# A change to a kernel

A Trainium2 kernel in Tile. Each change is traced through the code before it is run; then its result is given, and at the end why.

## The inputs

From the reference program:

~~~python
D_MODEL = 1024
BATCH = 1
SEQ = 128
DEPTH = 1
DEC_BATCH = 1
DEC_SEQ = 1024
PAST_LEN = 128
GRID_W = 64
N_HEADS_A = 8
DK_A = 64
DV_A = 2 * DK_A
E_A = N_HEADS_A * DV_A
N_HEADS_R = 8
DK_R = 64
DV_R = 2 * DK_R
E_R = N_HEADS_R * DV_R
CHUNK = 128
Q_BLOCK = 128
ROPE_BASE = 10000.0
QA_W = N_HEADS_A * 2 * DK_A
KA_W = N_HEADS_A * 2 * DK_A
VA_W = E_A
ZA_W = E_A
QR_W = N_HEADS_R * DK_R
KR_W = N_HEADS_R * DK_R
VR_W = E_R
ZR_W = E_R
IN_W = QA_W + KA_W + VA_W + ZA_W + QR_W + KR_W + VR_W + ZR_W
IN_SPLITS = (QA_W, QA_W + KA_W, QA_W + KA_W + VA_W, QA_W + KA_W + VA_W + ZA_W,
             QA_W + KA_W + VA_W + ZA_W + QR_W, QA_W + KA_W + VA_W + ZA_W + QR_W + KR_W,
             QA_W + KA_W + VA_W + ZA_W + QR_W + KR_W + VR_W)
DEEPNORM_ALPHA = (2.0 * DEPTH) ** 0.25
DEEPNORM_BETA = (8.0 * DEPTH) ** -0.25
MOD_EPS = 1e-6
LN_EPS = 1e-5
kernel_name = "diff_retention_adaln_prefix_step"
F32 = jnp.float32
_first_inputs = setup_inputs
~~~

The reference program's inputs, by name, type and shape:

~~~text
x_prompt: float32 [1, 128, 1024]
x_sample: float32 [1, 1024, 1024]
cache_attn_k: float32 [1, 1, 128, 8, 128]
cache_attn_v: float32 [1, 1, 128, 8, 128]
state_ret_fwd: float32 [1, 1, 8, 64, 128]
state_ret_bwd: float32 [1, 1, 8, 64, 128]
c: float32 [1, 1024]
c_ctx: float32 [1024]
w_mod: float32 [1, 1024, 3072]
b_mod: float32 [1, 3072]
w_in: float32 [1, 1024, 7168]
lam_params: float32 [1, 4, 64]
subln_g: float32 [1, 128]
ret_decay: float32 [1, 2, 8]
ret_gn_g: float32 [1, 1024]
w_pa: float32 [1, 1024, 1024]
w_pr: float32 [1, 1024, 1024]
w_gate: float32 [1, 1024, 2048]
b_gate: float32 [1, 2048]
w_out: float32 [1, 1024, 1024]
ln_g: float32 [1, 1024]
ln_b: float32 [1, 1024]
~~~

## The kernel

This version passes the check below. Parts that the changes do not touch are left out, as marked.

~~~python
import heapq
import math
from contextlib import ExitStack
import numpy as np
import concourse.bass as bass
import concourse.tile as tile
from concourse import mybir
from concourse._compat import with_exitstack
F32 = mybir.dt.float32
F32R = mybir.dt.float32r
AF = mybir.ActivationFunctionType
ALU = mybir.AluOpType
AX = mybir.AxisListType
PSUM = bass.MemoryType.PSUM
P = 128
D = 1024
KT = D // P
NL = 1024
NT = NL + P
NTILE = NT // P
NH = 8
CW = 384
NC = NT // CW
GRID_W = 64
ROPE_BASE = 10000.0
LAM_INIT = 0.8 - 0.6 * math.exp(-0.3 * 0)
ALPHA = 2.0 ** 0.25
MOD_EPS = 1e-6
LN_EPS = 1e-5
LATE_V = 4
SWAP = [i ^ 1 for i in range(32)]
class Sched:
    LAG = 0.2
    def __init__(self):
        self.t = 0.0
        self.e = {"act": 0.0, "dve": 0.0, "pool": 0.0}
        self.held = {"dve": [], "pool": []}
        self.q = []
        self.n = 0
        self.banks = {}
        self.pend = {}
        self.ready = {}
    def op(self, eng, cost, after=None, port=False):
# ... lines 44 to 57 left out
    def later(self, at, fn, tag=None):
        h = [fn]
        heapq.heappush(self.q, (at, self.n, h))
        self.n += 1
        if tag is not None:
            self.pend.setdefault(tag, []).append(h)
    @staticmethod
    def call(h):
        if h:
            h.pop()()
    def guard(self, tag, bufs):
        h = self.pend.get(tag, [])
        while len(h) >= bufs:
            self.call(h.pop(0))
    def due(self):
        while self.q and self.q[0][0] <= self.t:
            self.call(heapq.heappop(self.q)[2])
    def flush(self):
        while self.q:
            t, _, h = heapq.heappop(self.q)
            if h:
                self.t = max(self.t, t)
                self.call(h)
    def bank(self, tag):
        tok = [None]
        self.banks.setdefault(tag, []).append(tok)
        return tok
    def room(self, tag, bufs):
        h = self.banks.get(tag, [])
        if len(h) < bufs:
            return 0.0
        tok = h[-bufs]
        return lambda: tok[0]
    def spawn(self, gen):
        self.live.insert(0, gen)
    def run(self, streams, until):
        live = self.live = list(streams)
# ... lines 95 to 113 left out
def hybrid_step(ctx: ExitStack, tc: tile.TileContext, I: dict, O: dict):
# ... lines 115 to 117 left out
    def mm(out, lhsT, rhs, start, stop):
        n = rhs.free_size()
        sch.t += max(n / 2400 + 0.013, 0.11) if lhsT.dtype == F32R else max(n / 600 + 0.01, 0.22)
        nc.tensor.matmul(out, lhsT=lhsT, rhs=rhs, start=start, stop=stop)
    def tpose(out, in_):
        sch.t += 0.11
        nc.tensor.transpose(out, in_, ident)
    def act(out, in_, func=AF.Copy, after=None, **kw):
        nc.scalar.activation(out, in_, func, **kw)
        extra = sum(not isinstance(v, (int, float)) for v in kw.values())
        return sch.op("act", 0.06 + out.free_size() / 1200 + 0.09 * extra, after)
    def in_sbuf(*aps):
        return all(a.tensor.space != PSUM for a in aps)
    def v_tt(out, a, b, op, after=None):
        nc.vector.tensor_tensor(out, a, b, op=op)
        return sch.op("dve", 0.07 + out.free_size() / 960, after, in_sbuf(a, b))
    def v_ts(out, a, s1, s2, op0, op1=None, after=None, fast=False):
        kw = {} if op1 is None else {"op1": op1}
        nc.vector.tensor_scalar(out, a, s1, s2, op0=op0, **kw)
        return sch.op("dve", 0.12 + out.free_size() / (1920 if fast else 960), after, in_sbuf(out, a))
    def v_stt(out, a, s, b, op0, op1, after=None, **kw):
        nc.vector.scalar_tensor_tensor(out, a, s, b, op0=op0, op1=op1, **kw)
        return sch.op("dve", 0.12 + a.free_size() / 960, after, in_sbuf(a, b))
    def v_recip(out, a, after=None):
        nc.vector.reciprocal(out, a)
        return sch.op("dve", 0.07 + out.free_size() * 0.00625, after)
    def v_bn(out, a, after=None):
        nc.vector.bn_stats(out, a)
        return sch.op("dve", 0.07 + a.free_size() / 960, after)
    def p_tt(out, a, b, op, after=None):
        nc.gpsimd.tensor_tensor(out, a, b, op=op)
        return sch.op("pool", 0.2 + out.free_size() * (0.17 if op == ALU.pow else 0.00205), after, True)
    def p_ts(out, a, s1, op0, after=None):
        nc.gpsimd.tensor_scalar(out, a, s1, None, op0=op0)
        return sch.op("pool", 0.2 + out.free_size() * 0.0013, after, True)
    def hi_of(out, src, after=None):
        return act(out, src, after=after)
    def lo_of(eng, out, src, hi, after=None):
        return (v_tt if eng == "v" else p_tt)(out, src, hi.bitcast(F32), ALU.subtract, after)
    def rstd_of(out, var, eps, after=None):
        f = p_ts(out, var, eps, ALU.add, after)
        return p_tt(out, out, mhalf[:, 0:out.free_size()], ALU.pow, f)
    def dma(out, in_):
        nc.sync.dma_start(out=out, in_=in_)
# ... lines 162 to 172 left out
    const = ctx.enter_context(tc.tile_pool(name="const", bufs=1))
    big = ctx.enter_context(tc.tile_pool(name="big", bufs=1))
    wp = ctx.enter_context(tc.tile_pool(name="wp", bufs=2))
    pz = ctx.enter_context(tc.tile_pool(name="pz", bufs=1))
    PS = {}
    def psum_pool(es, tag, bufs):
        pool = es.enter_context(tc.tile_pool(name="ps_" + tag, bufs=bufs, space=PSUM, reuse_waits="tile"))
        PS[tag] = (pool, bufs)
        sch.banks.pop(tag, None)
    def room(tag):
        return sch.room(tag, PS[tag][1])
    def psum(tag, shape=(P, 512)):
        return PS[tag][0].tile(list(shape), F32, tag=tag, name=tag), sch.bank(tag)
    def psum_now(tag):
        t, tok = psum(tag)
        tok[0] = 0.0
        return t
    psum_pool(ctx, "dn", 2)
    Y = big.tile([P, 2, KT, NT], F32R, name="Y")
    ident = const.tile([P, P], F32, name="ident")
    ones = const.tile([P, 2], F32, name="ones")
    mhalf = const.tile([P, 16], F32, name="mhalf")
    bg = const.tile([P, 16], F32, name="bg")
    bm = const.tile([P, 24], F32, name="bm")
    subg = const.tile([P, 1], F32, name="subg")
    gng = const.tile([P, NH], F32, name="gng")
    nlam = const.tile([P, 1], F32, name="nlam")
    class Job:
        def __init__(self, kind, srcs, rhs, evac, gate=None, pool2=None, pre=None, need=None):
            self.kind, self.srcs, self.rhs, self.evac = kind, srcs, rhs, evac
            self.gate, self.pool2, self.pre = gate, pool2, pre
            self.raw, self.hi, self.lo = [], [], []
            self.ready = 0.0
            self.need = need
        def load(self):
            for s in self.srcs:
                r = wp.tile([P, 1024], F32, tag="raw", name="raw", bufs=3)
                dma(r, s)
                self.raw.append(r)
        def split_hi(self, i=0):
            self.hi.append((self.pool2 if i else wp).tile([P, 1024], F32R, tag="whi", name="whi"))
            self.ready = hi_of(self.hi[i], self.raw[i])
        def split_lo(self, eng="p", i=0):
            self.lo.append((self.pool2 if i else wp).tile([P, 1024], F32R, tag="wlo", name="wlo"))
            self.ready = lo_of(eng, self.lo[i], self.raw[i], self.hi[i], self.ready)
        def split(self, eng="p"):
            for i in range(len(self.raw)):
                self.split_hi(i)
                self.split_lo(eng, i)
        def views(self):
            n = KT if self.kind == "W" else 4
            return [[t.rearrange("p (k c) -> p k c", k=n) for t in x] for x in (self.hi, self.lo)]
        def k_step(self, ps, hi, lo, k, cs):
            mm(ps, hi[0][:, k, :], self.rhs(k)[:, 0, cs], k == 0, False)
            mm(ps, hi[0][:, k, :], self.rhs(k)[:, 1, cs], False, False)
            mm(ps, lo[0][:, k, :], self.rhs(k)[:, 0, cs], False, k == KT - 1)
        def run(self):
            yield self.ready
            hi, lo = self.views()
            if self.kind == "W":
                for c in range(NC):
                    cs = slice(c * CW, (c + 1) * CW)
                    yield room("dn")
                    if self.pre is not None:
                        self.pre(c)
                    ps, tok = psum("dn")
                    for k in range(KT):
                        if self.need is not None and c == 0:
                            yield self.need(k)
                        self.k_step(ps[:, :CW], hi, lo, k, cs)
# ... lines 243 to 246 left out
            else:
                for i in range(NTILE):
                    ts = slice(i * P, (i + 1) * P)
                    yield room("dn")
                    ps, tok = psum("dn")
                    for k in range(KT):
                        h, l = hi[k // 4][:, k % 4, :], lo[k // 4][:, k % 4, :]
# ... lines 254 to 256 left out
                        mm(ps[:, :256], r[:, 1, ts], h, False, k == KT - 1)
                        if k % 2 and k < KT - 1:
                            yield 0
                    tok[0] = self.evac(i, ps[:, :256])
                    yield 0
    def dense(nxt, mark):
        cur = nxt()
        cur.load()
        yield 0
        cur.split("v")
        ahead = nxt()
        ahead.load()
        yield 0
        while cur is not None:
            if ahead is not None:
                ahead.split()
            after = nxt() if ahead is not None else None
            if after is not None:
                after.load()
            if cur.gate is not None:
                yield cur.gate
            yield from cur.run()
            cur, ahead = ahead, after
        done[mark] = True
    def y_of(k):
        return Y[:, :, k, :]
    def load_decays(dec, kx, lp):
        rd = I["ret_decay"]
        dma(dec[:, 0:16], rd.rearrange("d h -> (d h)").partition_broadcast(P))
        rp = rd.rearrange("d (q two) -> two d q", two=2)
        for r in range(2):
            dst = dec[r * 64:(r + 1) * 64, 16:24].rearrange("p (d q) -> p d q", d=2)
            dma(dst, rp[r].partition_broadcast(64))
            dma(dec[r * 64:(r + 1) * 64, 24:32], rd[r].partition_broadcast(64))
        dma(kx, I["ret_kexp"])
        dma(lp, I["lam_params"].partition_broadcast(P))
    def phase_h(first, load_decays, decays_y):
        es = ExitStack()
        p0 = es.enter_context(tc.tile_pool(name="p0", bufs=1, reuse_waits="tile"))
        with es:
            xnT = p0.tile([P, KT, NT], F32, name="xnT")
            cond = p0.tile([P, KT, 2], F32, name="cond")
            sc = p0.tile([P, KT, 2], F32, name="sc")
            sh = p0.tile([P, KT, 2], F32, name="sh")
            m1 = p0.tile([P, KT, 2], F32, name="m1")
            def p0x(name):
                return p0.tile([P, D], F32, tag="xt", name=name, bufs=6)
            xt, wm = [], {}
            def load_x(i):
                if i in (6, 7):
                    t = pz.tile([P, NT], F32, tag="o_sb", name="xt", bufs=2)[:, :D]
                elif i == 8:
                    t = wp.tile([P, 1024], F32, tag="raw", name="raw", bufs=3)
                else:
                    t = p0x("xt")
                dma(t, I["x"][i])
                xt.append(t)
            def load_shift(j):
                t = wm["shift", j] = p0x("wm")
                dma(t, I["w_shift"][j])
            GS = ((0, 4), (0, 2), (2, 6))
            def load_wk(g, k):
                a, b = GS[g]
                n = 8 // (b - a)
                t = p0x("wk") if k == 6 or g == 1 else p0.tile([P, D], F32, tag="wk", name="wk", bufs=3)
                t = t.rearrange("p (k c) -> p k c", k=n)
                dma(t, I["w_scale_k" if g else "w_mod01"][k:k + n, :, a * P:b * P].rearrange("k p c -> p k c"))
                for i in range(n):
                    wm[g, k + i] = t[:, i, :]
# ... lines 326 to 335 left out
            junk = p0.tile([P, D], mybir.dt.bfloat16, name="junk")
            nc.gpsimd.memset(ones, 1.0 / P)
            nc.gpsimd.memset(mhalf, -0.5)
            act(sc, cond, AF.Tanh, scale=0.5)
            v_stt(sc, sc, 1.0, cond, ALU.add, ALU.mult)
            v_ts(sc, sc, 0.5, None, ALU.mult)
            nrm = {}
            def stats(i):
                st = p0.tile([P, 2, 6], F32, tag="st", name="st", bufs=2)
                for g in range(2):
                    v_bn(st[:, g, :], xt[i][:, g * 512:(g + 1) * 512])
                mv = p0.tile([P, 2], F32, tag="mv", name="mv", bufs=4)
                nc.vector.bn_aggr(mv, st)
                rs = p0.tile([P, 2], F32, tag="rs", name="rs", bufs=4)
                rstd_of(rs[:, 0:1], mv[:, 1:2], MOD_EPS)
                nrm[i] = (mv, rs)
            scb = []
            def cond_rows(r):
                scb.append(p0.tile([P, D], F32, name=f"scb{r}"))
                for g in range(2):
                    ps = psum_now("a")
                    for k in range(4):
                        mm(ps[:, k * P:(k + 1) * P], sc[:, 4 * g + k, r:r + 1].to_broadcast([P, P]), ident, True, True)
                    act(scb[r][:, g * 512:(g + 1) * 512], ps)
            def by_rows(j):
                for r in range(2):
                    v_stt(junk, wm["shift", j], 1.0, scb[r], ALU.mult, ALU.mult, accum_out=sh[:, j, r:r + 1])
                v_ts(sh[:, j, :], sh[:, j, :], bm[:, j:j + 1], None, ALU.add)
            scale_ps = {}
            def scale_k(g, k):
                n = (GS[g][1] - GS[g][0]) * P
                if k == 0:
                    scale_ps[g] = psum_now("tp" if g else "dn")
                mm(scale_ps[g][0:2, :n], sc[:, k, :], wm[g, k], k == 0, k == KT - 1)
            def scale_cols(g):
                n = GS[g][1] - GS[g][0]
                rows = p0.tile([2, 512], F32, tag="rows", name="rows")
                act(rows[:, :n * P], scale_ps[g][0:2, :n * P])
                tp = psum_now("tp")
                for j in range(n):
                    nc.tensor.transpose(tp[:, 2 * j:2 * j + 2], rows[:, j * P:(j + 1) * P], ident[0:2, 0:2])
                    sch.t += 0.107
                for j0, dst, a, m, one in (((0, m1, 0, 2, 1.0), (2, sh, 0, 2, 0.0)), ((0, m1, 2, 2, 1.0),),
                                           ((0, m1, 4, 4, 1.0),))[g]:
                    c0 = 8 + a if one else a
                    v_stt(dst[:, a:a + m, :], tp[:, 2 * j0:2 * (j0 + m)].rearrange("p (j r) -> p j r", r=2), one,
                          bm[:, c0:c0 + m].rearrange("p (j o) -> p j o", o=1).to_broadcast([P, m, 2]),
                          ALU.add, ALU.add)
            def normalise(i):
                mv, rs = nrm.pop(i)
                if by[i] == "a":
                    v_stt(rs[:, 1:2], mv[:, 0:1], -1.0, rs[:, 0:1], ALU.mult, ALU.mult)
                    act(xt[i], xt[i], AF.Identity, scale=rs[:, 0:1], bias=rs[:, 1:2])
                else:
                    v_ts(xt[i], xt[i], mv[:, 0:1], rs[:, 0:1], ALU.subtract, ALU.mult, fast=True)
# ... lines 391 to 396 left out
            for i in range(NTILE):
# ... lines 398 to 401 left out
                for g in range(2):
                    tp = psum_now("tp")
                    for k in range(4):
                        kk = g * 4 + k
# ... lines 406 to 408 left out
                for k in ((), (0, 1), (2,), (3,), (4,), (5,), (6, 7), (), ())[i]:
                    scale_k(0, k)
                if i >= 6:
                    (lambda: first[0].split_hi(), lambda: scale_cols(0), lambda: None)[i - 6]()
                if i == 7:
                    first[1].split_hi()
                if i == 2:
                    first[0].load()
                    first[1].load()
                    load_shift(2)
                    load_wk(1, 0)
# ... lines 420 to 423 left out
            def mod(j):
                hf = pz.tile([P, NT], F32, tag="o_sb", name="hf", bufs=2)
                def affine(c0, c1, r):
                    x, m, b = xnT[:, j, c0:c1], m1[:, j, r:r + 1], sh[:, j, r:r + 1]
                    if j:
                        act(hf[:, c0:c1], x, AF.Identity, scale=m, bias=b)
                    else:
                        v_ts(hf[:, c0:c1], x, m, b, ALU.mult, ALU.add, fast=True)
                if j:
                    affine(0, NL, 0)
                    affine(NL, NT, 1)
                    hi_of(Y[:, 0, j, :], hf)
                else:
                    affine(0, CW, 0)
                    affine(CW, 2 * CW, 0)
                    first[0].split_lo("v")
                    affine(2 * CW, NL, 0)
                    affine(NL, NT, 1)
                    for c in range(NC):
                        hi_of(Y[:, 0, j, c * CW:(c + 1) * CW], hf[:, c * CW:(c + 1) * CW])
                    first[1].split_lo("v")
                if 2 <= j < KT - 2:
                    by_rows(j + 2)
                lo_of("v", Y[:, 1, j, :], hf, Y[:, 0, j, :])
                if j < 2:
                    by_rows(j + 2)
                if j in (0, 2):
                    load_shift(2 * j + 4 - j)
                    load_shift(2 * j + 5 - j)
                if j == 2:
                    load_decays()
            mod(0)
            acc = [[psum_now(("dn", "dn", "a", "a", "a", "a")[3 * n + c]) for c in range(NC)] for n in range(2)]
            vw = [j.views() for j in first]
            def k_part(n, k, part):
                hi, lo = vw[n]
                for c in range(NC):
                    ps, cs = acc[n][c][:, :CW], slice(c * CW, (c + 1) * CW)
                    if part == 0:
                        mm(ps, hi[0][:, k, :], Y[:, 0, k, cs], k == 0, False)
                    elif part == 1:
                        mm(ps, lo[0][:, k, :], Y[:, 0, k, cs], False, False)
                    else:
                        mm(ps, hi[0][:, k, :], Y[:, 1, k, cs], False, k == KT - 1)
            for k in range(KT - 2):
                mod(k + 1)
                for part in range(3):
                    for n in range(2):
                        k_part(n, k, part)
                        if (k, part, n) in ((0, 1, 0), (2, 0, 1)):
                            scale_cols(1 + k // 2)
                    if part == 0 and k < 2:
                        for q in range(KT):
                            scale_k(k + 1, q)
# ... lines 478 to 481 left out
        def last_parts(n):
            for k in (KT - 2, KT - 1):
                for part in range(3):
                    k_part(n, k, part)
            for c in range(NC):
                first[n].evac(c, acc[n][c][:, :CW])
        return last_parts
    def v_job(p, pool2):
        def evac(i, ps):
            hh = pz.tile([P, CW], F32R, tag="goh", name="vh", bufs=2)[:, :256].rearrange("p (h d) -> p h d", h=2)
            ll = pz.tile([P, CW], F32R, tag="gol", name="vl", bufs=2)[:, :256].rearrange("p (h d) -> p h d", h=2)
# ... lines 493 to 495 left out
            if i == NTILE - 1:
                nv = pz.tile([P, CW], F32, tag="gt", name="nv", bufs=2)[:, :256]
# ... lines 498 to 505 left out
    def phase_a():
        es_ps = ExitStack()
        early = es_ps.enter_context(tc.tile_pool(name="early", bufs=1))
        dec = early.tile([P, 32], F32, name="dec")
        kx = early.tile([P, 16], F32, name="kx")
        lp = early.tile([P, 4, 64], F32, name="lp")
        psum_pool(es_ps, "a", 4)
        psum_pool(es_ps, "tp", 2)
        R = {}
        P_A = {}
        def r_job(nm, p):
            def evac(c, ps):
                cs = slice(c * CW, (c + 1) * CW)
                if nm == "qr":
                    R[nm, p] = P_A["qz"]
                    for e in range(2):
                        rows = slice(e * 64, (e + 1) * 64)
                        if p == 0 and e:
                            nc.vector.tensor_copy(P_A["qz"][rows, e, cs], ps[rows])
                            f = max(f, sch.op("dve", 0.07 + CW / 960))
                        else:
                            f = act(P_A["qz"][rows, e, cs], ps[rows])
                else:
                    if c == 0:
                        R[nm, p] = P_A["pa"].tile([P, NT], F32, tag=nm, name=nm)
# ... lines 531 to 536 left out
        def k_parts(dst, hb, lb):
            for m in range(2):
                r, o = slice(m * 64, m * 64 + 64), slice(64 - m * 64, 128 - m * 64)
                dma(dst(r, m), hb[r])
                dma(dst(o, m), lb[r])
        def qk_job(kind, h):
            k = kind == "k"
            st = {}
            def evac(c, ps):
# ... lines 546 to 548 left out
                if c == 0:
                    st["h"] = P_A["pa"].tile([P, NT], F32R, tag="qkh", name="qkh")
                    st["l"] = P_A["pa"].tile([P, NT], F32R, tag="qkl", name="qkl")
                hh, ll = st["h"], st["l"]
                sw = pz.tile([P, CW], F32, tag="tz", name="sw", bufs=2)
                rt = P_A["pa"].tile([P, CW], F32, tag="rt", name="rt", bufs=2)
# ... lines 555 to 581 left out
        def load_small():
            dma(bg, I["b_gate"])
            dma(subg, I["subln_g"])
            dma(gng, I["ret_gn_g"])
            p_ts(bg, bg, 0.5, ALU.mult)
            p_ts(subg, subg, (1.0 - LAM_INIT) * 0.25, ALU.mult)
            p_ts(gng, gng, 0.25, ALU.mult)
        first = [r_job("qr", 0), r_job("kr", 0)]
# ... lines 590 to 593 left out
        pa = es.enter_context(tc.tile_pool(name="pa", bufs=1, reuse_waits="tile"))
        pw2 = es.enter_context(tc.tile_pool(name="pw2", bufs=1, reuse_waits="tile"))
        P_A["pa"] = pa
        qz = P_A["qz"] = pa.tile([P, 2, NT], F32, name="qz")
        nc.gpsimd.memset(qz[64:128, 0, :], 0.0)
        nc.gpsimd.memset(qz[0:64, 1, :], 0.0)
        rc = P_A["rc"] = pa.tile([P, NL], F32, name="rc")
        rsn = P_A["rsn"] = pa.tile([P, NL], F32, name="rsn")
        lg = pa.tile([P, 32], F32, name="lg")
        DT = pa.tile([P, NH, P], F32, name="DT")
        RE = pa.tile([P, 2, P], F32, name="RE")
        kdec = pa.tile([P, 16], F32, name="kdec")
        g128 = pa.tile([P, NH], F32, name="g128")
        def decays():
            dma(RE, I["ret_const"][:, 4:6])
            cst = pa.tile([P, 4, P], F32, tag="inn", name="cst", bufs=2)
            dma(cst, I["ret_const"][:, 0:4])
            tmp = pa.tile([P, NTILE, P], F32, tag="U", name="tmp")
            s, s2, acc, yc, ln, big_y = [tmp[:, n, 0:32] for n in range(6)]
            big_y = big_y.bitcast(mybir.dt.uint32)
            y = dec
            v_ts(ln, y, -1.0, 1.0, ALU.mult, ALU.add)
            act(ln, ln, AF.Ln)
            v_ts(yc, y, 0.5, None, ALU.min)
            v_ts(s, yc, -1.0, 2.0, ALU.mult, ALU.add)
            v_recip(s, s)
            v_tt(s, s, yc, ALU.mult)
            v_tt(s2, s, s, ALU.mult)
            nc.vector.memset(acc, 1.0 / 15)
            for n in (13, 11, 9, 7, 5, 3, 1):
                v_tt(acc, acc, s2, ALU.mult)
                v_ts(acc, acc, 1.0 / n, None, ALU.add)
            v_stt(lg, acc, -2.0, s, ALU.mult, ALU.mult)
            v_ts(big_y, y, 0.5, None, ALU.is_gt)
            nc.vector.copy_predicated(lg, big_y, ln)
            v_tt(kdec, kx, lg[:, 0:16], ALU.mult)
            yield sch.t + 6.0
            load_small()
            lpr = lp[:, 0:4:2, :]
            v_tt(lpr, lpr, lp[:, 1:4:2, :], ALU.mult)
            sm = pa.tile([P, 2], F32, name="lsm")
            nc.vector.tensor_reduce(sm, lpr, axis=AX.X, op=ALU.add)
            yield sch.op("dve", 0.2)
            f = act(sm, sm, AF.Exp)
            yield f
            v_tt(nlam, sm[:, 1:2], sm[:, 0:1], ALU.subtract)
            v_ts(nlam, nlam, LAM_INIT, None, ALU.subtract)
            yield act(kdec, kdec, AF.Exp) + 1.3
            v_ts(kdec, kdec, 0.125, None, ALU.mult)
            act(g128, lg[:, 24:32], AF.Exp, scale=float(P))
            for h in range(NH):
                ef = pz.tile([P, CW], F32, tag="tz", name="ef", bufs=2)
                eb = pa.tile([P, P], F32, tag="ust", name="eb")
                act(ef[:, :P], cst[:, 0, :], AF.Exp, scale=lg[:, h:h + 1])
                yield act(eb[:, :P], cst[:, 1, :], AF.Exp, scale=lg[:, 8 + h:9 + h])
                v_tt(ef[:, :P], ef[:, :P], cst[:, 2, :], ALU.mult)
                v_tt(eb[:, :P], eb[:, :P], cst[:, 3, :], ALU.mult)
                v_tt(DT[:, h, :], ef[:, :P], eb[:, :P], ALU.add)
        def cache():
            ts = {}
            for n, nm in enumerate(("ck", "cv")):
                ts[nm] = pa.tile([P, NTILE * P], F32, tag=f"KD{n}", name="cache")
                dma(ts[nm][:, :NH * P], I[nm].rearrange("p h c -> p (h c)"))
            yield sch.t + 8.0
            for nm in ("ck", "cv"):
                t = ts[nm][:, :NH * P]
                hh = pa.tile([P, NL], F32, tag="QD", name="ch")
                ll = pa.tile([P, NL], F32, tag="SS", name="cl")
                f = hi_of(hh.bitcast(F32R), t)
                yield f
                f = p_tt(ll.bitcast(F32R), t, hh, ALU.subtract, f)
                hb = hh.rearrange("p (h c) -> p h c", h=NH)
                lb = ll.rearrange("p (h c) -> p h c", h=NH)
                if nm == "ck":
                    kd = Kd.rearrange("h p m c -> p m h c")
                    k_parts(lambda r, m: kd[r, m, :, 0:P], hb, lb)
                else:
                    vd = Vd.rearrange("h p s i d -> p s i h d")
                    dma(vd[:, 0, 0], hb)
                    dma(vd[:, 1, 0], lb)
                yield f + 3.0
        def vr_job(p):
            def evac(i, ps):
                if i == 0:
                    R["vr", p] = pa.tile([P, NTILE, 256], F32, tag="vr", name="vr")
                f = act(R["vr", p][:, i, :], ps)
                if i == NTILE - 1:
                    done["vr", p] = f
                return f
            return Job("V", [I["w_vr"][p, 0], I["w_vr"][p, 1]], y_of, evac, pool2=pw2)
        GR = ((0, 4), (4, 4), (8, 1))
        NCH = NL // P
        S0 = {}
        def load_s0(h):
            if h < NH:
                S0[h] = pa.tile([P, P], F32, tag="s0", name="s0", bufs=2)
                dma(S0[h], I["s0"][h])
        def core():
# ... lines 692 to 694 left out
            for p in range(4):
                yield lambda: done.get(("vr", p))
                qr, kr, vr = R["qr", p], R["kr", p], R["vr", p]
                RT = pa.tile([P, 2, P], F32, tag="RT", name="RT")
                for d in range(2):
                    rt_f = act(RT[:, d, :], RE[:, d, :], AF.Exp, scale=lg[:, 16 + d * 4 + p:17 + d * 4 + p])
                KD = [pa.tile([P, NTILE, 2, 64], F32, tag=f"KD{e}", name="KD") for e in range(2)]
# ... lines 702 to 712 left out
                for e in range(2):
# ... lines 714 to 716 left out
                    QD = pa.tile([P, NL], F32, tag="QD", name="QD")
# ... lines 718 to 721 left out
                    SS = pa.tile([P, NCH, P], F32, tag="SS", name="SS")
# ... lines 723 to 728 left out
                    for g0, gn in (GR[2], GR[0], GR[1]):
# ... lines 730 to 735 left out
                        if gn == 1:
                            ust = pa.tile([P, P], F32, tag="ust", name="ust")
# ... lines 738 to 750 left out
                    osb = pa.tile([P, NTILE, P], F32, tag="U", name="osb")
                    stt = pa.tile([P, NTILE, 6], F32, tag="stt", name="stt")
                    mv = pa.tile([P, NTILE, 2], F32, tag="mvr", name="mvr")
                    outs, o_tok = {}, []
                    def inner(g0, gn):
                        ips, tok = psum("a", (P, 4, P))
                        for i in range(gn):
                            ts = slice((g0 + i) * P, (g0 + i + 1) * P)
                            mm(ips[:, i, :], kr[:, ts], qr[:, e, ts], True, True)
                        t = pa.tile([P, 4, P], F32, tag="inn", name="inn", bufs=2)
                        tok[0] = v_tt(t[:, :gn], ips[:, :gn], DT[:, h:h + 1, :].to_broadcast([P, gn, P]), ALU.mult)
                        return g0, gn, t, tok[0]
# ... lines 763 to 788 left out
                    rstd = pa.tile([P, NTILE], F32, tag="rstd", name="rstd")
                    f = rstd_of(rstd, mv[:, :, 1], LN_EPS, f)
                    normed = [None]
                    def norm():
                        for c in range(NTILE):
                            normed[0] = v_ts(osb[:, c, :], outs[c], mv[:, c, 0:1], rstd[:, c:c + 1],
                                             ALU.subtract, ALU.mult)
                        for tok in o_tok:
                            tok[0] = normed[0]
                    sch.later(f, norm)
                    yield lambda: normed[0]
                    on = pz.tile([P, NT], F32, tag="o_sb", name="on", bufs=2)
                    for g0, gn in GR:
# ... lines 802 to 805 left out
                        tok[0] = act(on[:, g0 * P:(g0 + gn) * P].rearrange("p (c i) -> p c i", i=P), tp[:, :gn],
                                     scale=gng[:, h:h + 1])
                    dma(ONd[h], on)
                    done["core", h] = tok[0]
        jobs = []
        for p in range(4):
            if p:
                jobs += [r_job("qr", p), r_job("kr", p)]
            jobs += [vr_job(p), qk_job("k", 2 * p)] if p else [vr_job(0)]
            jobs += [qk_job("q", 2 * p), qk_job("k", 2 * p + 1)]
            jobs += [qk_job("q", 2 * p + 1)] if p > 1 else [v_job(p, pw2), qk_job("q", 2 * p + 1)]
        last = jobs[-1].evac
        def last_evac(c, ps):
            f = last(c, ps)
            if c == NC - 1:
                done["A"] = True
            return f
        jobs[-1].evac = last_evac
        todo.extend(jobs)
        dma(rc, I["rope_c"])
# ... lines 826 to 828 left out
        last_parts(1)
        sch.run([core(), stream], lambda: "A" in done and ("core", NH - 1) in done)
        sch.flush()
        es.close()
        es_ps.close()
    def gate_out(c, ps, o, dst, h):
        cs = slice(c * CW, (c + 1) * CW)
        sch.guard("silu", 1)
        sch.guard("tz", 2)
        tz = pz.tile([P, CW], F32, tag="tz", name="tz", bufs=2)
        hh = pz.tile([P, CW], F32R, tag="goh", name="goh", bufs=2)
        zc = hh.bitcast(F32)
        f = act(tz, ps, AF.Tanh, scale=0.5)
        if sch.e["dve"] <= f:
            f2 = f3 = v_stt(tz, tz, 1.0, ps, ALU.add, ALU.mult, f)
        else:
            f2, f3 = act(zc, ps), None
        def silu():
            f = f3 or v_stt(tz, tz, 1.0, zc, ALU.add, ALU.mult, f2)
            sch.later(p_tt(tz, tz, o, ALU.mult, f), fin, "tz")
        sch.later(f2, silu, "silu")
        def fin():
            ll = pz.tile([P, CW], F32R, tag="gol", name="gol", bufs=2)
            f = hi_of(hh, tz)
            lo_of("p", ll, tz, hh, f)
            dma(dst[0, h, :, cs], hh.bitcast(F32))
            dma(dst[1, h, :, cs], ll.bitcast(F32))
            if c == NC - 1:
                done["gate_out", h, dst is OAd] = True
        return f2
    def phase_b():
        Kt, Vt, Qt, OS, eps = {}, {}, {}, {}, {}
        W = []
        state = {"tp": 0, "fin": 0, "sq": 0}
        X = {}
        def load_x(k):
            for s in range(2):
                dma(X[k][:, s, :].bitcast(F32), ORd[s, k])
            done["x", k] = sch.t + 6.0
        def load_k(h):
            t = kx.tile([P, 2, 1280], F32R, tag="K", name="K", bufs=2)
            if h < NH:
                dma(t.bitcast(F32), Kd[h])
                Kt[h] = t
            else:
                X[h - NH] = t[:, :, :NT]
                if ("gate_out", h - NH, False) in done:
                    load_x(h - NH)
        vseq = [(h, g) for h in range(NH) for g in range(3)]
        def load_v():
            if vseq:
                h, g = vseq.pop(0)
                assert ("v", h) in done
                t = Vt[h, g] = pb.tile([P, 2, 3, P], F32R, tag="V", name="V", bufs=4)
                dma(t.bitcast(F32), Vd[h, :, :, 3 * g:3 * g + 3])
        def load_vp(h):
            t = Vt[h, 3] = pb.tile([P, 2, 1, P], F32R, tag="Vp", name="Vp", bufs=1)
            dma(t.bitcast(F32), Vd[h, :, :, 9:10])
        def load_q(h, c):
            n = 256 if c < 4 else P
            cs = slice(c * 256, c * 256 + n)
            a = pb.tile([P, 2, 256], F32R, tag="QH", name="QH", bufs=2)
            b = pb.tile([P, 2, 256], F32R, tag="QL", name="QL", bufs=2)
            for t, q in ((a, Qh), (b, Ql)):
                src = q[h].rearrange("(m p) t -> p m t", m=2)
                for r in range(2):
                    dma(t[r * 64:(r + 1) * 64, :, :n].bitcast(F32), src[:, :, cs])
            Qt[h, c] = (a, b)
        seq = [(h, c) for h in range(NH) for c in range(5)]
        def softmax_stream():
            n = 0
            yield sch.t + 20.0
            for si, (h, c) in enumerate(seq):
                if c == 0:
                    eps[h] = pb.tile([P, NTILE], F32, tag="eps", name="eps", bufs=3)
# ... lines 904 to 907 left out
                K = Kt[h]
                QH, QL = Qt[h, c]
                lat = c < 4
                w = 1152 if lat else P
                for t in range(2 if lat else 1):
                    yield lambda: 0.0 if state["tp"] >= n - 4 and state["fin"] >= n - 1 else None
                    qs = slice(t * P, (t + 1) * P)
                    E = [pb.tile([P, 1152], F32, tag=f"E{m}", name="E", bufs=5 - 3 * m) for m in range(2)]
                    s = pb.tile([P, 2], F32, tag="s", name="s", bufs=3)
                    nm = pb.tile([P, 2], F32, tag="nm", name="nm", bufs=3)
                    def fin(E=E, s=s, w=w, e2=eps[h][:, 2 * c + t:2 * c + t + 1]):
                        r = pb.tile([P, 2], F32, tag="r", name="r", bufs=3)
# ... lines 920 to 940 left out
                        def exps(m=m, ps=ps[:, :nb, :kw], tok=tok, f=f, E=E, s=s, nm=nm, fin=fin, nb=nb, kw=kw):
                            tok[0] = act(E[m][:, :nb * kw].rearrange("p (b k) -> p b k", b=nb), ps, AF.Exp, after=f,
                                         bias=nm[:, m:m + 1], accum_out=s[:, m:m + 1])
                            if m:
                                sch.later(tok[0], fin)
# ... lines 946 to 948 left out
        def rms(h, o_sb, ms):
            yield lambda: ms[1] if len(ms) == 2 else None
            rs = pb.tile([P, NTILE], F32, tag="rs", name="rs", bufs=2)
# ... lines 952 to 956 left out
            rt = pb.tile([NTILE, P], F32, tag="rst", name="rst")
# ... lines 958 to 960 left out
            for c in range(NC):
                rb.append(pb.tile([P, CW], F32, tag="rec", name="rb", bufs=2))
# ... lines 963 to 972 left out
        def pv_stream():
# ... lines 974 to 977 left out
            for h in range(NH):
                yield lambda: 0.0 if h < 2 or ("gate_out", h - 2, True) in done else None
                o_sb = pz.tile([P, NT], F32, tag="o_sb", name="o_sb", bufs=2)
                ms = [pb.tile([P, NTILE], F32, tag="ms", name="ms", bufs=2)]
                sch.spawn(rms(h, o_sb, ms))
                for c in range(5):
# ... lines 984 to 995 left out
                    def pv(g):
                        for kt, hi, lo in g[0]:
                            V, vk = (Vt[h, kt // 3], kt % 3) if lat else (Vt[h, 3], 0)
                            first, last = kt == tiles[0], kt == tiles[-1]
                            mm(o[:, :n], V[:, 0, vk, :], hi, first, False)
                            mm(o[:, :n], V[:, 0, vk, :], lo, False, False)
                            mm(o[:, :n], V[:, 1, vk, :], hi, False, last)
                            if c == 3 and kt % 3 == 2:
                                load_v()
                    prev = None
                    for g in groups:
# ... lines 1007 to 1011 left out
                        hi = pb.tile([P, 2, 256], F32R, tag="wTh", name="wTh", bufs=2)
                        lo = pb.tile([P, 2, 256], F32R, tag="wTl", name="wTl", bufs=2)
                        m = len(g)
                        f = hi_of(hi[:, :m, :n], tp[:, :m, :n])
                        def low(lo=lo[:, :m, :n], tp=tp[:, :m, :n], hi=hi[:, :m, :n], f=f, tok=tok):
                            tok[0] = lo_of("v", lo, tp, hi, f)
                        sch.later(f, low)
# ... lines 1019 to 1036 left out
                    sq = pb.tile([P, 256], F32, tag="sq", name="sq", bufs=1)
                    act(sq[:, :n], o[:, :n], AF.Square)
                    otok[0] = act(o_sb[:, cs], o[:, :n], scale=subg)
                    def post(sq=sq, c=c, nq=nq, ms=ms, f=otok[0]):
                        yield f
                        yield room("tp")
                        sp, tok = psum("tp")
                        for q in range(nq):
                            mm(sp[:, 2 * q:2 * q + 2], sq[:, q * P:(q + 1) * P], ones, True, True)
                        state["sq"] = 0
                        tok[0] = v_ts(ms[0][:, 2 * c:2 * c + nq], sp[:, 0:2 * nq:2], 1.0, None, ALU.mult)
                        if c == 4:
                            ms.append(tok[0])
# ... lines 1050 to 1052 left out
        def vt_job(h):
            def evac(c, ps):
                t = pz.tile([P, CW], F32, tag="gt", name="vt", bufs=2)
                f = act(t, ps)
                def turn():
# ... lines 1058 to 1062 left out
                    hh = pz.tile([P, CW], F32R, tag="goh", name="vh", bufs=2)
                    ll = pz.tile([P, CW], F32R, tag="gol", name="vl", bufs=2)
                    f2 = hi_of(hh, tp[:, :CW])
                    if c == NC - 1:
                        nv = pz.tile([P, CW], F32, tag="gt", name="nv", bufs=2)[:, :P]
                        f2 = act(nv, tp[:, 2 * P:CW])
                        dma(O["nv"][:, h * P:(h + 1) * P], nv)
                    def low():
                        tok[0] = lo_of("v", ll, tp[:, :CW], hh, f2)
                        for s, v in enumerate((hh, ll)):
                            dma(Vd[h, :, s, 1 + 3 * c:4 + 3 * c], v.bitcast(F32).rearrange("p (i d) -> p i d", i=3))
                        if c == NC - 1:
                            done["v", h] = True
# ... lines 1076 to 1079 left out
        def z_job(h):
            def evac(c, ps):
                return gate_out(c, ps, OS[h][:, c * CW:(c + 1) * CW], OAd, h)
            return Job("W", [I["w_za"][h]], y_of, evac, gate=lambda: done.get(("attn", h)))
        def zr_job(h):
            t = {}
            def pre(c):
                t[c] = pz.tile([P, CW], F32, tag="gt", name="gt", bufs=2)
                dma(t[c], ONd[h, :, c * CW:(c + 1) * CW])
            def evac(c, ps):
                return gate_out(c, ps, t[c], ORd, h)
            return Job("W", [I["w_zr"][h]], y_of, evac, pre=pre)
        def g_job(j):
            def evac(c, ps):
                if j < 2 and c == 1:
                    t = pz.tile([P, CW], F32, tag="tz", name="gt", bufs=2)
                else:
                    t = pz.tile([P, CW], F32, tag="gt", name="gt", bufs=2)
                f = act(t, ps, AF.Tanh, scale=0.5, bias=bg[:, j:j + 1])
                dma(Gd[j, :, c * CW:(c + 1) * CW], t)
                return f
            return Job("W", [I["w_gate"][j]], y_of, evac)
        D_ = {}
        def merge_in(kind, j, c):
# ... lines 1104 to 1110 left out
            g = pz.tile([P, CW], F32, tag="gt", name="gt", bufs=2)
# ... lines 1112 to 1114 left out
            else:
                m = pz.tile([P, CW], F32, tag="tz", name="tz", bufs=2)
# ... lines 1117 to 1119 left out
            def pre(c):
                merge_in(0, j, c)
                if c:
                    dma(Y[:, c - 1, j, :].bitcast(F32), OAd[c - 1, j])
            def evac(c, ps):
                t = D_[0, j, c]
                f = v_stt(t, t, 1.0, ps, ALU.add, ALU.mult)
                dma(Td[j, :, c * CW:(c + 1) * CW], t)
                merge_in(0, j, c + 1)
                return f
            return Job("W", [I["w_pr"][j]], lambda k: X[k], evac, pre=pre,
                       need=lambda k: lambda: done.get(("x", k)))
        def w_out_load(n):
            if n in (3, 4):
                r = D_["pd"].tile([P, D], F32, tag="y", name="wo", bufs=2)
            else:
                r = wp.tile([P, 1024], F32, tag="raw", name="raw", bufs=3)
            dma(r, I["w_out"][n // 4, n % 4])
            D_["wo", n] = r
        def w_out_split(n):
            g, k2 = divmod(n, 4)
            r3 = D_.pop(("wo", n)).rearrange("p (k c) -> p k c", k=2)
            hs = Y[:, 0, 2 * k2:2 * k2 + 2, g * 512:(g + 1) * 512]
            ls = Y[:, 1, 2 * k2:2 * k2 + 2, g * 512:(g + 1) * 512]
            f = hi_of(hs, r3)
            lo_of("v" if n % 2 else "p", ls, r3, hs, f)
        def pa_job(j):
            def pre(c):
                merge_in(1, j, c)
                if j == KT - 2 and c:
                    w_out_load(2 + c)
                if j == KT - 1 and c < 2:
                    for n in (0, 1) if c == 0 else (2,):
                        w_out_load(n)
# ... lines 1154 to 1176 left out
        def nxt():
            if late_v and len(gates) <= (13,13,11,11,)[-len(late_v)]:
                return vt_job(late_v.pop(0))
            if zs and ("z", zs[0]) in done:
                return z_job(zs.pop(0))
            if len(gates) > 14:
                return g_job(gates.pop(0))
            free = len(gates) - (0 if "B" in done else spare)
            if free > 0 and len(gates) > 2 * len(zrs) + 6:
                return g_job(gates.pop(0))
            if zrs:
                return zr_job(zrs.pop(0))
            if free > 0:
                return g_job(gates.pop(0))
            if zs:
                return z_job(zs.pop(0))
            if gates:
                return g_job(gates.pop(0))
            if prs:
                return pr_job(prs.pop(0))
            if pas:
                return pa_job(pas.pop(0))
            return None
        yield nxt
        es_k = ExitStack()
        kx = es_k.enter_context(tc.tile_pool(name="kx", bufs=1, reuse_waits="tile"))
        es = ExitStack()
        pb = es.enter_context(tc.tile_pool(name="pb", bufs=1, reuse_waits="tile"))
# ... lines 1205 to 1212 left out
        pd = es_d.enter_context(tc.tile_pool(name="pd", bufs=1, reuse_waits="tile"))
        D_["pd"] = pd
        for k in range(2, KT):
            X[k] = pd.tile([P, 2, NT], F32R, name=f"X{k}")
        psum_pool(es_d, "tp", 2)
        psum_pool(es_d, "e", 4)
        def x_loads():
            for k in range(KT):
                if ("x", k) not in done:
                    yield lambda: 0.0 if ("gate_out", k, False) in done else None
                    load_x(k)
                    yield sch.t + 3.6
        def ada_gate():
            yield lambda: 0.0 if ("gate_out", NH - 1, True) in done else None
            yield sch.t + 5.0
            scb = [pz.tile([P, NT], F32, tag="o_sb", name="o_sb", bufs=2) for _ in range(2)]
            junk = pd.tile([P, D], F32, tag="gl", name="junk", bufs=1)
# ... lines 1230 to 1235 left out
            gc = pz.tile([P, CW], F32R, tag="gol", name="gc", bufs=2).bitcast(F32)[:, :2 * KT]
            gc = gc.rearrange("p (r j) -> p r j", r=2)
            ws = []
            for j in range(KT + 1):
                if j < KT:
                    ws.append(pd.tile([P, D], F32, tag="y", name="gw", bufs=2))
# ... lines 1242 to 1255 left out
            gt = pz.tile([P, CW], F32R, tag="goh", name="gtr", bufs=2).bitcast(F32)[0:16, :P]
# ... lines 1257 to 1259 left out
            gl = D_["gl"] = pd.tile([P, D], F32, tag="gl", name="gl", bufs=1)
            dma(gl, gated[0:8].rearrange("t d -> (t d)").partition_broadcast(P))
            for nm in ("ln_g", "ln_b"):
                yield sch.t + 3.0
                t = D_[nm] = pz.tile([P, NT], F32, tag="o_sb", name="o_sb", bufs=2)
# ... lines 1265 to 1270 left out
        def out_stream():
            T = {}
            WS = [512] * (NTILE - 1) + [256]
            def begin(i):
                sch.guard("y", 2)
                y = pd.tile([P, D], F32, tag="y", name="y", bufs=2)
                xt = wp.tile([P, 1024], F32, tag="raw", name="raw", bufs=3)
                dma(xt, I["x"][i])
                gl = D_["gl"]
                if i == NTILE - 1:
                    gl = wp.tile([P, 1024], F32, tag="raw", name="raw", bufs=3)
                    dma(gl, gated[8:16].rearrange("t d -> (t d)").partition_broadcast(P))
                sm = pz.tile([P, CW], F32R, tag="gol", name="sm", bufs=2).bitcast(F32)
                n = D // WS[i]
                T[i] = y, xt, gl, sm[:, 0:6 * n].rearrange("p (g s) -> p g s", g=n), sm[:, 24:26], sm[:, 26:27], []
            def part(i, c0, w):
                ts, gs = slice(i * P, (i + 1) * P), slice(c0, c0 + w)
                y, xt, gl, st, mv, rs, pcs = T[i]
# ... lines 1289 to 1309 left out
                def fin():
                    for _, _, gs in pcs:
                        v_stt(y[:, gs], y[:, gs], rs, lnb[:, gs], ALU.mult, ALU.add)
                        dma(O["y"][i, :, gs], y[:, gs])
# ... lines 1314 to 1356 left out
def _cols(w):
    n = w.shape[1] // P
    return w.reshape(KT, P, n, P).transpose(2, 1, 0, 3).reshape(n, P, KT * P)
def _rows(w, width, per):
    g = w.shape[1] // width
    return w.reshape(KT // per, per, P, g, width).transpose(3, 0, 2, 1, 4).reshape(g, KT // per, P, per * width)
def _col(v):
    return v.reshape(-1, P).T
# ... lines 1365 to 1400 left out
_OUTS = {"y": (NTILE, P, D), "nk": (NH, P, P), "nv": (P, D), "st": (NH, P, P)}
def kernel(**inputs):
# ... lines 1403 to 1408 left out
    for name, a in _layout({k: np.asarray(v) for k, v in inputs.items()}).items():
        a = np.ascontiguousarray(a)
        arrays[f"in_{name}"] = a
        ins[name] = nc.dram_tensor(f"in_{name}", a.shape, _mybir.dt.from_np(a.dtype), kind="ExternalInput").ap()
    for name, shape in _OUTS.items():
        outs[name] = nc.dram_tensor(f"out_{name}", shape, _mybir.dt.float32, kind="ExternalOutput").ap()
# ... lines 1415 to 1430 left out
~~~

## The check

Each version is built for the chip and then run in the instruction-level simulator with its race detector on. The run must end, and the outputs must be finite and agree with the reference within bounds. A version can fail by a data race, a semaphore race, a deadlock, NaN or inf, wrong values, a read of memory that it has not written, or a refusal by the build. The simulator fills memory that was never written with NaN and refuses most reads of bytes that still belong to an earlier tile. Tile gives a tile its slot at its first write; tiles of one tag take their slots in the order in which the code first writes them, while other ready work may be reordered; a deadlock over slots is found when the kernel is built.

## Change 1, to the kernel above

~~~diff
--- before.py
+++ after.py
@@ -204,6 +204,7 @@
             self.raw, self.hi, self.lo = [], [], []
             self.ready = 0.0
             self.need = need
+            self.low = "p"
         def load(self):
             for s in self.srcs:
                 r = wp.tile([P, 1024], F32, tag="raw", name="raw", bufs=3)
@@ -269,7 +270,7 @@
         yield 0
         while cur is not None:
             if ahead is not None:
-                ahead.split()
+                ahead.split(ahead.low)
             after = nxt() if ahead is not None else None
             if after is not None:
                 after.load()
@@ -365,13 +366,17 @@
             def scale_k(g, k):
                 n = (GS[g][1] - GS[g][0]) * P
                 if k == 0:
-                    scale_ps[g] = psum_now("tp" if g else "dn")
+                    scale_ps[g] = psum_now(("dn", "a", "tp")[g])
                 mm(scale_ps[g][0:2, :n], sc[:, k, :], wm[g, k], k == 0, k == KT - 1)
+            rows_of = {}
+            def scale_rows(g):
+                n = GS[g][1] - GS[g][0]
+                rows_of[g] = p0.tile([2, 512], F32, tag="rows", name="rows")
+                act(rows_of[g][:, :n * P], scale_ps[g][0:2, :n * P])
             def scale_cols(g):
                 n = GS[g][1] - GS[g][0]
-                rows = p0.tile([2, 512], F32, tag="rows", name="rows")
-                act(rows[:, :n * P], scale_ps[g][0:2, :n * P])
-                tp = psum_now("tp")
+                rows = rows_of[g]
+                tp = psum_now("a" if g == 1 else "tp")
                 for j in range(n):
                     nc.tensor.transpose(tp[:, 2 * j:2 * j + 2], rows[:, j * P:(j + 1) * P], ident[0:2, 0:2])
                     sch.t += 0.107
@@ -408,9 +413,11 @@
                         tp.rearrange("p (k c) -> p k c", k=4))
                 for k in ((), (0, 1), (2,), (3,), (4,), (5,), (6, 7), (), ())[i]:
                     scale_k(0, k)
-                if i >= 6:
-                    (lambda: first[0].split_hi(), lambda: scale_cols(0), lambda: None)[i - 6]()
+                if i == 6:
+                    scale_rows(0)
                 if i == 7:
+                    first[0].split_hi()
+                    scale_cols(0)
                     first[1].split_hi()
                 if i == 2:
                     first[0].load()
@@ -453,6 +460,9 @@
                 if j == 2:
                     load_decays()
             mod(0)
+            for q in range(4):
+                scale_k(1, q)
+            scale_b = scale_ps[1]
             acc = [[psum_now(("dn", "dn", "a", "a", "a", "a")[3 * n + c]) for c in range(NC)] for n in range(2)]
             vw = [j.views() for j in first]
             def k_part(n, k, part):
@@ -470,11 +480,16 @@
                 for part in range(3):
                     for n in range(2):
                         k_part(n, k, part)
-                        if (k, part, n) in ((0, 1, 0), (2, 0, 1)):
+                        if (k, part, n) == (0, 0, 1):
+                            for q in range(4, KT):
+                                scale_k(1, q)
+                            scale_rows(1)
+                        if (k, part, n) in ((0, 1, 1), (2, 0, 1)):
                             scale_cols(1 + k // 2)
-                    if part == 0 and k < 2:
+                    if (k, part) == (1, 0):
                         for q in range(KT):
-                            scale_k(k + 1, q)
+                            scale_k(2, q)
+                        scale_rows(2)
                 if k == 2:
                     next(stream)
             mod(KT - 1)
@@ -641,14 +656,15 @@
             yield act(kdec, kdec, AF.Exp) + 1.3
             v_ts(kdec, kdec, 0.125, None, ALU.mult)
             act(g128, lg[:, 24:32], AF.Exp, scale=float(P))
+            ef = pa.tile([P, NH, P], F32, tag="SS", name="ef")
+            eb = pa.tile([P, NL], F32, tag="QD", name="eb").rearrange("p (h i) -> p h i", i=P)
             for h in range(NH):
-                ef = pz.tile([P, CW], F32, tag="tz", name="ef", bufs=2)
-                eb = pa.tile([P, P], F32, tag="ust", name="eb")
-                act(ef[:, :P], cst[:, 0, :], AF.Exp, scale=lg[:, h:h + 1])
-                yield act(eb[:, :P], cst[:, 1, :], AF.Exp, scale=lg[:, 8 + h:9 + h])
-                v_tt(ef[:, :P], ef[:, :P], cst[:, 2, :], ALU.mult)
-                v_tt(eb[:, :P], eb[:, :P], cst[:, 3, :], ALU.mult)
-                v_tt(DT[:, h, :], ef[:, :P], eb[:, :P], ALU.add)
+                act(ef[:, h, :], cst[:, 0, :], AF.Exp, scale=lg[:, h:h + 1])
+                f = act(eb[:, h, :], cst[:, 1, :], AF.Exp, scale=lg[:, 8 + h:9 + h])
+                yield f
+            v_tt(ef, ef, cst[:, 2:3, :].to_broadcast([P, NH, P]), ALU.mult)
+            yield v_tt(eb, eb, cst[:, 3:4, :].to_broadcast([P, NH, P]), ALU.mult)
+            yield v_tt(DT, ef, eb, ALU.add)
         def cache():
             ts = {}
             for n, nm in enumerate(("ck", "cv")):
@@ -821,6 +837,7 @@
                 done["A"] = True
             return f
         jobs[-1].evac = last_evac
+        jobs[0].low = "v"
         todo.extend(jobs)
         dma(rc, I["rope_c"])
         dma(rsn, I["rope_s"])
~~~

### Trace

1. The hunks, in order.
- `Job.__init__` gains `self.low = "p"`; `dense` calls `ahead.split(ahead.low)`. Touches `raw`, `whi`, `wlo`.
- `scale_k` takes its accumulator from `("dn", "a", "tp")[g]`. Group 1 moves from tag "tp" to tag "a".
- `scale_rows(g)` is split out of `scale_cols`: `rows` tile [2, 512] in `p0`. `scale_cols` reads `rows_of[g]` and takes its transpose tile from "a" for g == 1, else "tp".
- Tile loop: `scale_rows(0)` at i == 6; `first[0].split_hi()`, `scale_cols(0)`, `first[1].split_hi()` at i == 7.
- After `mod(0)`: `scale_k(1, 0..3)`, then the unused `scale_b`.
- k loop: `scale_k(1, 4..7)` and `scale_rows(1)` after (0, 0, 1); `scale_cols(1)` after (0, 1, 1), formerly (0, 1, 0); group 2 matmuls and `scale_rows(2)` at (1, 0).
- `decays`: `ef` and `eb` become whole [P, 8, 128] tiles in tags "SS" and "QD"; the products are three wide vector operations.
- `jobs[0].low = "v"`.

2. `low`. `split(eng)` hands the string to `lo_of`, where "v" selects `v_tt` and anything else `p_tt`. The default "p" equals the old default of `split`. `jobs[0]` is `vr_job(0)`, so its subtraction runs on VectorE over `raw` and `whi`, both [P, 1024] SBUF tiles starting at partition 0. Both inputs start in one quadrant. Every job built by `Job(...)` has the attribute. Nothing is wrong here.

3. Tile loop. Is `scale_ps[0]` complete before `scale_rows(0)`? The tuple gives (6, 7) at i == 6, so `scale_k(0, 6)` and `scale_k(0, 7)` come just before it, with stop at k == 7. `rows_of[0]` is written at i == 6 and read at i == 7 in `scale_cols(0)`, under the same name. The transposes write columns 0..7 of a "tp" tile, and the `v_stt` operations read columns 0..3 and 4..7. `first[0].load()` runs at i == 2, before the moved `split_hi`. `mod(0)` needs `m1[:, 0]` and `sh[:, 0]`, which `scale_cols(0)` writes. This closes.

4. Banks. `psum` builds tiles of (P, 512) F32, 2 KiB per partition, one bank each. The pools are "dn" with 2, "a" with 4 and "tp" with 2: all 8 banks. So "a" has exactly 4 slots, and a slot is released only after its tile's last accessor.

5. Tiles of tag "a" from the end of the tile loop on, in code order of first write:
- S: `scale_ps[1]`, first written by `scale_k(1, 0)` after `mod(0)`.
- `acc` uses ("dn", "dn", "a", "a", "a", "a")[3 * n + c]. n = 0 gives dn, dn, a; n = 1 gives a, a, a. Call the "a" ones A02, A10, A11, A12.
- `k_part(0, 0, 0)` first writes A02; `k_part(1, 0, 0)` first writes A10, A11, A12.
- T: the transpose tile of `scale_cols(1)`, first written after (0, 1, 1).
That is six tiles over four slots. The `cond_rows` tiles before them are each evacuated by `act(scb[r]...)`; its call site is left out, but they depend on nothing in this loop.

6. Can A12 get a slot? S, A02, A10 and A11 fill the four. A12 waits for S, whose last reader is `act(rows_of[1][:, :n * P], scale_ps[1][0:2, :n * P])`. In the code that comes after `k_part(1, 0, 0)`, together with `scale_k(1, 4..7)`. Those four matmuls need no new slot, only S, `sc` and `wm`, so unless the code fixes TensorE's order they may be scheduled ahead of the A12 matmul as other ready work. With that reordering S is evacuated and A12 takes its slot. The lines that load the rest of `wm[1, ...]` are partly left out; nothing rests on them. Taken alone, this shortage can be resolved.

7. Can T get a slot? After step 6 the slots hold A02, A10, A11 and A12. T is later than all of them in tag order, so it cannot be first written before A12. T therefore needs one of the four accumulators released. Each is written by `k_part` for every k from 0 to 7 (stop at `k == KT - 1`) and read last by `first[n].evac(c, acc[n][c][:, :CW])` in `last_parts`. None is released before its k = 7 matmuls.

8. Do the k = 7 matmuls depend on T? `scale_cols(1)` has the entry `((0, m1, 2, 2, 1.0),)`, so `v_stt` reads T and writes `m1[:, 2:4]`. `mod(2)` does `act(hf[:, c0:c1], x, AF.Identity, scale=m, bias=b)` with `m = m1[:, j, r:r + 1]`, j = 2, then writes `Y[:, 0, 2, :]` and `Y[:, 1, 2, :]` from `hf`. `k_part(n, 2, part)` reads `Y[:, ., 2, .]` and adds into all six accumulators. So the evacuation needs the k = 2 sums, these need `m1[:, 2]`, that needs T, and T needs an evacuated accumulator. The cycle is closed.

9. Does reordering break it? The A tiles' lifetimes include k = 2 whatever the order, and the `v_stt` that fills `m1[:, 2:4]` is a true data dependency of `mod(2)`. The order of first writes within tag "a" fixes A12 before T. Could another write supply `m1[:, 2:4]`? Group 0 writes `m1` 0..1 and `sh` 0..1, group 2 writes `m1` 4..7. No. Could "a" have more slots? `psum_pool(es_ps, "a", 4)` is the printed pool, and all eight banks are taken. The passing version put both S and T in "tp", whose two slots hold no accumulator.

10. Group 2: `scale_k(2, 0..7)` fills a "tp" tile at (1, 0), `scale_rows(2)` reads it, and `scale_cols(2)` at (2, 0, 1) takes another "tp" tile. Two slots are enough. `rows` has one slot: `scale_rows(2)` waits for the transposes of `scale_cols(1)`, which come earlier in the code. No second cycle starts here, although it would inherit the one in step 8.

11. `decays`. `ef` and `eb` are 4096 bytes per partition, matching `SS` and `QD` as used by `cache` and `core`. The broadcast operands `cst[:, 2:3, :]` and `cst[:, 3:4, :]` are [P, 8, 128] SBUF views, read only, legal for VectorE. All eight slices of each tile are written before the wide products. One question stays open: if `ef` and `eb` were first written between `ch` (QD) and `cl` (SS) of `cache`, then `eb` would wait for `ch` and `cl` for `ef`. The order in which the two generators run is in left-out lines, so no finding rests on it.

12. Weighing. The certain fault is met first, in the opening projection: T is the fifth simultaneously live tile of a four-slot tag, and its slot holders depend on its contents. It holds on every schedule. No bytes are misread, because the tile simply never gets a slot. The build should find the cycle and stop with a deadlock over the "a" slots.

Verdict before the run: it deadlocks (chance of passing: 3 in 100).

### Result

The version deadlocked.

~~~text
DeadlockException: Deadlock detected!
Tile a_439 (needed by I-453, InstMatmult from kernel.py::121) is waiting for a slot of tag 'a' (without tag= or offset=, a tile's tag is its name) of pool 'ps_a' (bufs=4); all of that tag's slots are held by a_429, a_436, a_437, a_438.
If the tiles on a line above must be live at the same time, raise bufs= for their tag or give some of them another tag.
  line 1432, in kernel: with _tile.TileContext(nc) as tc:
~~~

## Trying a fix

Four slots of "a" are held while a fifth tile asks. From I-453 and the name numbers, a_429 is very likely `scale_ps[1]`, a_436 to a_438 are A02, A10 and A11 of step 5, and a_439 is A12, first written by `k_part(1, 0, 0)`. The code evacuates `scale_ps[1]` only afterwards, following `scale_k(1, 4..7)`; the run shows that the build did not bring that work forward, as step 6 allowed. `("dn", "a", "tp")[g]` set it off. Behind it stands the cycle of steps 7 and 8: the transpose tile of `scale_cols(1)` also asks for "a" while four accumulators wait for `m1[:, 2:4]`. Both short-lived tiles have to leave "a". The pool cannot grow, as all eight banks are taken, and "tp" holds no accumulator.

~~~diff
--- before.py
+++ after.py
@@ -367,5 +367,5 @@
                 n = (GS[g][1] - GS[g][0]) * P
                 if k == 0:
-                    scale_ps[g] = psum_now(("dn", "a", "tp")[g])
+                    scale_ps[g] = psum_now(("dn", "tp", "tp")[g])
                 mm(scale_ps[g][0:2, :n], sc[:, k, :], wm[g, k], k == 0, k == KT - 1)
             rows_of = {}
@@ -377,5 +377,5 @@
                 n = GS[g][1] - GS[g][0]
                 rows = rows_of[g]
-                tp = psum_now("a" if g == 1 else "tp")
+                tp = psum_now("tp")
                 for j in range(n):
                     nc.tensor.transpose(tp[:, 2 * j:2 * j + 2], rows[:, j * P:(j + 1) * P], ident[0:2, 0:2])
~~~

Tag "a" then holds only the four accumulators in this loop. "tp" serves `scale_ps[1]`, its transposes, `scale_ps[2]` and its transposes in that order; each is released by `scale_rows` or `v_stt` before a third slot is wanted, so two suffice. The early first matmuls, split row copies and wide decay products stay. The open risk is the order of `ef` and `eb` against `ch` and `cl` over "SS" and "QD", which rests on left-out lines. That leaves passing likely. Chance of passing: 82 in 100.

The patched version passed the check.

The pass confirms that with `scale_ps[1]` and the transpose tile in "tp" the build finds slots; it was not run on a chip. The patch cures the fault and gives up group 1's move to "a". The two hunks were not tested apart. "Both short-lived tiles have to leave" is too strong: `scale_ps[1]` could stay if `scale_rows(1)` came before the first write of the fourth "a" accumulator. The forecast's doubt about `ef` and `eb`, which rested on left-out lines, did not show as a fault.

## Why change 1 failed

The deciding rule is that a fifth tile cannot be first written in a tag of four slots unless the last use of one of the four holders is scheduled ahead of that write. It comes from the pool's size, the code and the message. Before the change, the partial sum and its transposes used "tp", where no accumulator lives, so the accumulators had "a" to themselves. The return of the transpose tile removes a second demand on "a", which the accumulators could not release in time; no run tested that hunk alone.

On a chip. The build stops while the instructions are being ordered, so no program exists and nothing reaches a chip.

The trace in hindsight. The verdict of a deadlock held, but the waiter was wrong: the message names the fourth "a" accumulator, not T. Steps 4 and 5 held the deciding count. Step 6, "this shortage can be resolved", is false for this build, and rested on a guess about reordering. Its "nothing rests on them" holds for the loads: whether `scale_k(1, 4..7)` could pass the A12 matmul depends on whether the code fixes TensorE's order, which is in left-out lines. Step 7, "After step 6 the slots hold A02, A10, A11 and A12", is false: they held S, A02, A10 and A11. Step 12, "T is the fifth simultaneously live tile", is false: A12 is the fifth, and its wait is met before the cycle over T that the step says "is met first". The cycle of step 8 follows from the code but was not run; the patched version has T in "tp" and lacks it. Step 11's doubt is closed for the build by the patched version, which keeps those lines.

To carry over. When a short-lived tile moves into a tag that long-lived tiles will fill, count the live tiles at each first write in code order, and do not count on later work that would release a slot passing the instruction that waits for one.
